# Prologue rework: the RMS statistics and scaling of x shared between ScalarE and VectorE, with staged release of the first transposes and earlier weight splits

A Trainium2 kernel in raw Bass, reviewed for correctness before it was run.

## The reference

~~~python
import jax, jax.numpy as jnp
from jax import lax
import numpy as np
D_MODEL = 2048
BATCH = 1
SEQ = 256
DEPTH = 1
RMS_EPS = 1e-6
ATTN_HEADS = 16
ATTN_HEAD_DIM = 128
Q_LORA = 512
KV_LORA = 256
IDX_HEADS = 16
IDX_DIM = 64
INDEX_TOPK = 256
Q_BLOCK = 128
SSM_EXPAND = 2
SSM_INNER = SSM_EXPAND * D_MODEL
SSM_HEAD_DIM = 64
SSM_HEADS = SSM_INNER // SSM_HEAD_DIM
SSM_GROUPS = 8
SSM_HEADS_PER_GROUP = SSM_HEADS // SSM_GROUPS
SSM_STATE = 128
SSM_CONV = 4
SSM_CONV_DIM = SSM_INNER + 2 * SSM_GROUPS * SSM_STATE
SSM_CHUNK = 256
PEER_HEADS = 8
PEER_NKEYS = 128
PEER_EXPERTS = PEER_NKEYS * PEER_NKEYS
PEER_KEY_DIM = 128
PEER_TOPK = 16
PEER_BLOCK = 128
IN_WIDTHS = (Q_LORA, KV_LORA, IDX_DIM, IDX_HEADS, SSM_INNER, SSM_CONV_DIM, SSM_HEADS, D_MODEL, D_MODEL)
IN_WIDTH = sum(IN_WIDTHS)
IN_OFFSETS = tuple(int(o) for o in np.cumsum(IN_WIDTHS)[:-1])
kernel_name = "hybrid_dsa_mamba2_peer_block"
def rms_norm(x, g):
    xf = x.astype(jnp.float32)
    y = xf * lax.rsqrt(jnp.mean(xf * xf, axis=-1, keepdims=True) + RMS_EPS)
    return (y * g.astype(jnp.float32)).astype(x.dtype)
def to_blocks(a, blk):
    b, s = a.shape[:2]
    return a.reshape(b, s // blk, blk, *a.shape[2:]).swapaxes(0, 1)
def from_blocks(a):
    nb, b, blk = a.shape[:3]
    return a.swapaxes(0, 1).reshape(b, nb * blk, *a.shape[3:])
def sparse_attention(q, k, v, q_idx, k_idx, w_idx):
    b, s = q.shape[:2]
    k_top = min(INDEX_TOPK, s // 4)
    n_blk = s // Q_BLOCK
    s_pos = jnp.arange(s)
    scale = ATTN_HEAD_DIM ** -0.5
    idx_scale = IDX_DIM ** -0.5
    def block(args):
        t0, qb, qib, wib = args
        t_pos = t0 + jnp.arange(Q_BLOCK)
        logits = jnp.einsum('bqhd,bsd->bqhs', qib, k_idx)
        score = jnp.einsum('bqhs,bqh->bqs', jax.nn.relu(logits), wib).astype(jnp.float32) * idx_scale
        causal = s_pos[None, :] <= t_pos[:, None]
        score = jnp.where(causal[None], score, -jnp.inf)
        _, sel = lax.top_k(score, k_top)
        kg = jax.vmap(lambda kk, ii: kk[ii])(k, sel)
        vg = jax.vmap(lambda vv, ii: vv[ii])(v, sel)
        att = jnp.einsum('bqhd,bqkhd->bqhk', qb, kg).astype(jnp.float32) * scale
        valid = sel <= t_pos[None, :, None]
        att = jnp.where(valid[:, :, None, :], att, -jnp.inf)
        p = jax.nn.softmax(att, axis=-1).astype(vg.dtype)
        return jnp.einsum('bqhk,bqkhd->bqhd', p, vg)
    t0s = jnp.arange(n_blk) * Q_BLOCK
    out = lax.map(block, (t0s, to_blocks(q, Q_BLOCK), to_blocks(q_idx, Q_BLOCK), to_blocks(w_idx, Q_BLOCK)))
    return from_blocks(out)
def ssd_scan(xs, dt, a_neg, bm, cm):
    b, s = xs.shape[:2]
    pad = (-s) % SSM_CHUNK
    n_c = (s + pad) // SSM_CHUNK
    def chunks(a):
        a = jnp.pad(a, [(0, 0), (0, pad)] + [(0, 0)] * (a.ndim - 2))
        return a.reshape(b, n_c, SSM_CHUNK, *a.shape[2:]).swapaxes(0, 1)
    causal = jnp.tril(jnp.ones((SSM_CHUNK, SSM_CHUNK), bool))
    def step(state, inp):
        xc, dtc, bc, cc = inp
        cum = jnp.cumsum(dtc * a_neg, axis=1)
        diff = cum[:, :, None, :] - cum[:, None, :, :]
        decay = jnp.exp(jnp.where(causal[None, :, :, None], diff, -jnp.inf))
        cb = jnp.repeat(jnp.einsum('btgn,bsgn->btsg', cc, bc), SSM_HEADS_PER_GROUP, axis=-1)
        y_intra = jnp.einsum('btsh,bshp->bthp', cb * decay * dtc[:, None, :, :], xc)
        ch = jnp.repeat(cc, SSM_HEADS_PER_GROUP, axis=2)
        bh = jnp.repeat(bc, SSM_HEADS_PER_GROUP, axis=2)
        y_inter = jnp.einsum('bthn,bhpn->bthp', ch, state) * jnp.exp(cum)[..., None]
        w_end = jnp.exp(cum[:, -1:, :] - cum) * dtc
        new_state = state * jnp.exp(cum[:, -1, :])[:, :, None, None] + jnp.einsum('bsh,bshn,bshp->bhpn', w_end, bh, xc)
        return new_state, y_intra + y_inter
    state0 = jnp.zeros((b, SSM_HEADS, SSM_HEAD_DIM, SSM_STATE), jnp.float32)
    _, y = lax.scan(step, state0, (chunks(xs), chunks(dt), chunks(bm), chunks(cm)))
    return y.swapaxes(0, 1).reshape(b, n_c * SSM_CHUNK, SSM_HEADS, SSM_HEAD_DIM)[:, :s]
def mamba2_mixer(z, xbc, dt_raw, conv_w, conv_b, dt_bias, a_log, d_skip, g_ssm):
    b, s = z.shape[:2]
    xbc = lax.conv_general_dilated(xbc, conv_w[:, None, :], window_strides=(1,), padding=[(SSM_CONV - 1, 0)],
                                   dimension_numbers=('NWC', 'WIO', 'NWC'), feature_group_count=SSM_CONV_DIM) + conv_b
    xbc = jax.nn.silu(xbc)
    xs, bm, cm = jnp.split(xbc, [SSM_INNER, SSM_INNER + SSM_GROUPS * SSM_STATE], axis=-1)
    xs = xs.reshape(b, s, SSM_HEADS, SSM_HEAD_DIM).astype(jnp.float32)
    bm = bm.reshape(b, s, SSM_GROUPS, SSM_STATE).astype(jnp.float32)
    cm = cm.reshape(b, s, SSM_GROUPS, SSM_STATE).astype(jnp.float32)
    dt = jax.nn.softplus(dt_raw.astype(jnp.float32) + dt_bias.astype(jnp.float32))
    a_neg = -jnp.exp(a_log.astype(jnp.float32))
    y = ssd_scan(xs, dt, a_neg, bm, cm)
    y = y + d_skip.astype(jnp.float32)[:, None] * xs
    y = y.reshape(b, s, SSM_INNER) * jax.nn.silu(z.astype(jnp.float32))
    yg = y.reshape(b, s, SSM_GROUPS, SSM_INNER // SSM_GROUPS)
    yg = yg * lax.rsqrt(jnp.mean(yg * yg, axis=-1, keepdims=True) + RMS_EPS)
    y = yg.reshape(b, s, SSM_INNER) * g_ssm.astype(jnp.float32)
    return y.astype(z.dtype)
def peer_ffn(h, w_peer_q, peer_keys, peer_u, peer_v):
    b, s, _ = h.shape
    q = (h @ w_peer_q).reshape(b, s, PEER_HEADS, 2, PEER_KEY_DIM)
    sc = jnp.einsum('bshcd,hckd->bshck', q, peer_keys).astype(jnp.float32)
    s1, i1 = lax.top_k(sc[..., 0, :], PEER_TOPK)
    s2, i2 = lax.top_k(sc[..., 1, :], PEER_TOPK)
    cand_s = (s1[..., :, None] + s2[..., None, :]).reshape(b, s, PEER_HEADS, PEER_TOPK * PEER_TOPK)
    cand_i = (i1[..., :, None] * PEER_NKEYS + i2[..., None, :]).reshape(b, s, PEER_HEADS, PEER_TOPK * PEER_TOPK)
    top_s, pos = lax.top_k(cand_s, PEER_TOPK)
    eid = jnp.take_along_axis(cand_i, pos, axis=-1)
    gate = jax.nn.softmax(top_s, axis=-1).astype(h.dtype)
    def block(args):
        hb, eb, gb = args
        u = peer_u[eb]
        act = jax.nn.gelu(jnp.einsum('bthkd,btd->bthk', u, hb), approximate=False)
        vv = peer_v[eb]
        return jnp.einsum('bthk,bthkd->btd', gb * act, vv)
    out = lax.map(block, (to_blocks(h, PEER_BLOCK), to_blocks(eid, PEER_BLOCK), to_blocks(gate, PEER_BLOCK)))
    return from_blocks(out)
def hybrid_layer(x, g_norm1, w_in, g_cq, g_ckv, w_uq, w_ukv, g_qn, g_kn, w_iq, w_o_attn,
                 conv_w, conv_b, dt_bias, a_log, d_skip, g_ssm, w_o_ssm, w_out,
                 g_norm2, w_peer_q, peer_keys, peer_u, peer_v):
    b, s, _ = x.shape
    h = rms_norm(x, g_norm1)
    proj = h @ w_in
    c_q, c_kv, k_idx, w_idx, z, xbc, dt_raw, gate_a, gate_b = jnp.split(proj, IN_OFFSETS, axis=-1)
    cq = rms_norm(c_q, g_cq)
    ckv = rms_norm(c_kv, g_ckv)
    q = rms_norm((cq @ w_uq).reshape(b, s, ATTN_HEADS, ATTN_HEAD_DIM), g_qn)
    kv = (ckv @ w_ukv).reshape(b, s, ATTN_HEADS, 2 * ATTN_HEAD_DIM)
    k = rms_norm(kv[..., :ATTN_HEAD_DIM], g_kn)
    v = kv[..., ATTN_HEAD_DIM:]
    q_idx = (cq @ w_iq).reshape(b, s, IDX_HEADS, IDX_DIM)
    attn = sparse_attention(q, k, v, q_idx, k_idx, w_idx * IDX_HEADS ** -0.5)
    y_a = attn.reshape(b, s, ATTN_HEADS * ATTN_HEAD_DIM) @ w_o_attn
    y_b = mamba2_mixer(z, xbc, dt_raw, conv_w, conv_b, dt_bias, a_log, d_skip, g_ssm) @ w_o_ssm
    mixed = jax.nn.sigmoid(gate_a) * y_a + jax.nn.sigmoid(gate_b) * y_b
    x = x + mixed @ w_out
    x = x + peer_ffn(rms_norm(x, g_norm2), w_peer_q, peer_keys, peer_u, peer_v)
    return x
def setup_inputs(seed: int = 0) -> dict:
    key = jax.random.key(seed)
    ks = jax.random.split(key, 26)
    L = DEPTH
    f32 = jnp.float32
    def nrm(k, shape, fan_in):
        return jax.random.normal(k, shape, f32) * (fan_in ** -0.5)
    def gain(k, n):
        return 1.0 + 0.02 * jax.random.normal(k, (L, n), f32)
    dt0 = jnp.exp(jax.random.uniform(ks[13], (L, SSM_HEADS), f32, minval=float(np.log(1e-3)), maxval=float(np.log(1e-1))))
    return {
        "x": jax.random.normal(ks[0], (BATCH, SEQ, D_MODEL), f32),
        "g_norm1": gain(ks[1], D_MODEL),
        "w_in": nrm(ks[2], (L, D_MODEL, IN_WIDTH), D_MODEL),
        "g_cq": gain(ks[3], Q_LORA),
        "g_ckv": gain(ks[4], KV_LORA),
        "w_uq": nrm(ks[5], (L, Q_LORA, ATTN_HEADS * ATTN_HEAD_DIM), Q_LORA),
        "w_ukv": nrm(ks[6], (L, KV_LORA, ATTN_HEADS * 2 * ATTN_HEAD_DIM), KV_LORA),
        "g_qn": gain(ks[7], ATTN_HEAD_DIM),
        "g_kn": gain(ks[8], ATTN_HEAD_DIM),
        "w_iq": nrm(ks[9], (L, Q_LORA, IDX_HEADS * IDX_DIM), Q_LORA),
        "w_o_attn": nrm(ks[10], (L, ATTN_HEADS * ATTN_HEAD_DIM, D_MODEL), ATTN_HEADS * ATTN_HEAD_DIM),
        "conv_w": nrm(ks[11], (L, SSM_CONV, SSM_CONV_DIM), SSM_CONV),
        "conv_b": 0.02 * jax.random.normal(ks[12], (L, SSM_CONV_DIM), f32),
        "dt_bias": dt0 + jnp.log(-jnp.expm1(-dt0)),
        "a_log": jnp.log(jax.random.uniform(ks[14], (L, SSM_HEADS), f32, minval=1.0, maxval=16.0)),
        "d_skip": 1.0 + 0.1 * jax.random.normal(ks[15], (L, SSM_HEADS), f32),
        "g_ssm": gain(ks[16], SSM_INNER),
        "w_o_ssm": nrm(ks[17], (L, SSM_INNER, D_MODEL), SSM_INNER),
        "w_out": nrm(ks[18], (L, D_MODEL, D_MODEL), D_MODEL),
        "g_norm2": gain(ks[19], D_MODEL),
        "w_peer_q": nrm(ks[20], (L, D_MODEL, PEER_HEADS * 2 * PEER_KEY_DIM), D_MODEL),
        "peer_keys": nrm(ks[21], (L, PEER_HEADS, 2, PEER_NKEYS, PEER_KEY_DIM), PEER_KEY_DIM),
        "peer_u": nrm(ks[22], (L, PEER_EXPERTS, D_MODEL), D_MODEL),
        "peer_v": nrm(ks[23], (L, PEER_EXPERTS, D_MODEL), PEER_HEADS),
    }
def reference(x, g_norm1, w_in, g_cq, g_ckv, w_uq, w_ukv, g_qn, g_kn, w_iq, w_o_attn,
              conv_w, conv_b, dt_bias, a_log, d_skip, g_ssm, w_o_ssm, w_out,
              g_norm2, w_peer_q, peer_keys, peer_u, peer_v):
    for layer in range(DEPTH):
        x = hybrid_layer(x, g_norm1[layer], w_in[layer], g_cq[layer], g_ckv[layer], w_uq[layer], w_ukv[layer],
                         g_qn[layer], g_kn[layer], w_iq[layer], w_o_attn[layer],
                         conv_w[layer], conv_b[layer], dt_bias[layer], a_log[layer], d_skip[layer], g_ssm[layer],
                         w_o_ssm[layer], w_out[layer], g_norm2[layer], w_peer_q[layer], peer_keys[layer],
                         peer_u[layer], peer_v[layer])
    return x
_drawn_inputs = setup_inputs
def setup_inputs(seed=0):
    import zlib
    import numpy as np
    out = dict(_drawn_inputs(seed))
    spreads = {}
    factors = {'g_cq': 3.142,
     'g_ckv': 5.605,
     'g_qn': 6.281,
     'g_kn': 7.519,
     'g_ssm': 16.726,
     'conv_b': 3.958,
     'g_norm2': 7.468}
    for name, (base, spread) in spreads.items():
        noise = np.random.default_rng([zlib.crc32(name.encode()), seed]).standard_normal(out[name].shape)
        drawn = base * np.exp(spread * noise) if base else spread * noise
        out[name] = __import__('jax').numpy.asarray(drawn.astype(out[name].dtype))
    for name, factor in factors.items():
        out[name] = (out[name] * factor).astype(out[name].dtype)
    return out
~~~

## The kernel before

This version passed the check below.

Parts that the change does not touch are left out, as marked.

~~~python
from contextlib import ExitStack
import concourse.bass as bass
from concourse import mybir
ALU = mybir.AluOpType
ACT = mybir.ActivationFunctionType
AX = mybir.AxisListType
F32 = mybir.dt.float32
F32R = mybir.dt.float32r
I32 = mybir.dt.int32
U32 = mybir.dt.uint32
P = 128
BANK = 512
PIECE_KC = 2
RING = 4
AHEAD = RING - 1
U_RING = 4
V_RING = 8
GROUP = 32
NEG = -1.0e30
FAR = 3.0e38
TAKEN = -3.4e38
EPS = 1e-6
RSQRT_MAGIC = float(0x5F3759DF)
# ... lines 24 to 42 left out
def hybrid_block(nc, x, g_norm1, w_in, g_cq, g_ckv, w_uq, w_ukv, g_qn, g_kn, w_iq, w_o_attn,
                 conv_w, conv_b, dt_bias, a_log, d_skip, g_ssm, w_o_ssm, w_out,
                 g_norm2, w_peer_q, peer_keys, peer_u, peer_v, out):
    T, D = x.shape[1], x.shape[2]
    NT = T // P
    KC = D // P
    QL, KVL = g_cq.shape[1], g_ckv.shape[1]
    HD = g_qn.shape[1]
    HEADS = w_uq.shape[2] // HD
    IDXH = 16
    IDXD = w_iq.shape[2] // IDXH
    TOPK = T // 4
    SH = dt_bias.shape[1]
    INNER = g_ssm.shape[1]
    SG = 8
    GH = SH // SG
    SHD = INNER // SH
    CONVD = conv_w.shape[2]
    CC = CONVD // P
    XC = INNER // P
    TAPS = conv_w.shape[1]
    PH = peer_keys.shape[1]
    NK = peer_keys.shape[3]
    PK = 16
# ... lines 67 to 76 left out
    KP = KC // PIECE_KC
# ... lines 78 to 81 left out
    J = 4
    J_P = 2 + 2 + KP
    n_ya = n_attn + (J - 1) * J_P + 4
    n_ssm = n_ya + 4 * KP
    YA_EARLY = 2 * (J - 1)
    YA_ORDER = [(b, k) for ks in (range(YA_EARLY), range(YA_EARLY, KP)) for b in range(2) for k in ks]
    YA_ORDER += [(b, k) for b in (2, 3) for k in range(KP)]
    G_P = 4 * KP
# ... lines 90 to 115 left out
    COLS = 5 * CC + KC + XC + (QL + KVL) // P + 2 + KC
# ... lines 117 to 201 left out
    cum_dram = nc.dram_tensor("cum_dram", (SG, GH * T), F32, kind="Internal").ap()
    UNITS = NT * PH
# ... lines 204 to 254 left out
    with ExitStack() as ctx:
        def sem(name):
            return ctx.enter_context(nc.semaphore(name))
        acc = [ctx.enter_context(nc.psum_tensor(f"acc{i}", [P, 2, BANK], F32)) for i in "AB"]
        A, B = acc
        small = ctx.enter_context(nc.psum_tensor("small", [P, 2, BANK], F32))
        pair_d = ctx.enter_context(nc.psum_tensor("pair_d", [P, 2, BANK], F32))
# ... lines 262 to 311 left out
        y_full = sem("y_full")
        y_taken = sem("y_taken")
        y_gated = sem("y_gated")
        y_squared = sem("y_squared")
        yn_ready = sem("yn_ready")
        yb_ready = sem("yb_ready")
        gated_a = sem("gated_a")
        mixed = sem("mixed")
        rstd2_ready = sem("rstd2_ready")
        late_landed = [sem(f"late_landed{i}") for i in range(3)]
        x1_squared = sem("x1_squared")
        h2_ready = sem("h2_ready")
        unit_ids = sem("unit_ids")
        top_ready = sem("top_ready")
        gate_exp = sem("gate_exp")
        u_landed = [sem(f"u_landed{i}") for i in range(U_RING)]
        v_landed = [sem(f"v_landed{i}") for i in range(V_RING)]
        u_free = sem("u_free")
        v_free = sem("v_free")
        v_ids = sem("v_ids")
        shared = sem("shared")
        gelued = sem("gelued")
        weighed = sem("weighed")
        scaled = sem("scaled")
        merged = sem("merged")
        summed = sem("summed")
        stored = sem("stored")
        U_turn_x = 1
        S0_dve = 1 + 8
        U_first = 9
        U_idx = U_first + 4
        U_cum = U_idx + IDXH
        U_attn = U_cum + 1
        J_AD = 3
        J_U, J_ACT, J_DVE = 12, 4, 8
        sf_act_j, sf_dve_j = IDXH, U_first + 4 + 1
        U_ssm = U_attn + J * J_U
        G_U, G_ACT, G_DVE = 4, 2, 2
        sf_act_g, sf_dve_g = sf_act_j + J * J_ACT, sf_dve_j + J * J_DVE
        U_late = U_ssm + SG * G_U
        sf_act_l, sf_dve_l = sf_act_g + SG * G_ACT, sf_dve_g + SG * G_DVE
        T_j = 8 + 3
        T_g = T_j + J * 2
        T_l = T_g + SG * 2
        af_dve_j, af_act_j = 4, 2
        af_dve_y, af_act_y = af_dve_j + J * J_AD - 1, af_act_j + 3 * J
        af_dve_g, af_act_g = af_dve_y, af_act_y + 4
        af_dve_l, af_act_l = af_dve_g + 5 * SG, af_act_g + 2 * SG
        N_CONSTS = 3
        CQ_AT = (4, 5)
        BC0_AT = (4, 9, 14)
        POOL_SPLITS = KP + 3
        FIRST_TOP = KP
        TOP_TICKS = 6
        X1_AT = (4, 5)
        SCORES_AT = 0
        LEAD = PK + 3
        def top_units(u):
            return range(2 * u, 2 * u + 2) if u < 8 else range(0)
        V_IN_U = PK * (UNITS - 1)
        def v_ring(n):
# ... lines 373 to 387 left out
        class At:
            def __init__(self, k, index=0, per=0):
                self.k, self.index, self.per = k, index, per
            def plus(self, n):
                return At(self.k + n, self.index, self.per)
            def count(self, add=0):
                return self.index * self.per + (self.k + add) if self.per else self.k + add
            def landed(self):
                loads, per = self.k // RING + 1, self.per // RING
# ... lines 397 to 411 left out
        def _(sp):
            for t in range(NT):
                sp.dma_start(x_sb[:, t, :], x[0, t * P:(t + 1) * P, :]).then_inc(x_landed[t], 16)
            def piece(n, local, w, row0, col0, width=BANK):
                slot = local % RING
# ... lines 417 to 480 left out
        def _(pool):
# ... lines 482 to 505 left out
            for i, t in enumerate((tri, ones, ones)):
                pool.tensor_copy(cum_rhs0[:, i, :], t[:, :]).then_inc(consts, 1)
            taps = columns[:, 0:(TAPS + 1) * CC].rearrange("p (k c) -> p k c", c=CC)
            pool.wait_ge(small_free_dve, 1)
# ... lines 510 to 548 left out
            for d in range(4):
# ... lines 550 to 552 left out
                steps.wait()
                pool.tensor_tensor(ya[:, :, cols], ya[:, :, cols], yb[:, :, cols], ALU.add).then_inc(mixed, 1)
            pool.wait_ge(small_free_dve, sf_dve_l)
            pool.wait_ge(acc_free_dve, af_dve_l)
# ... lines 557 to 608 left out
        def _(act):
            def split(at):
                slot = at.k % RING
                act.wait_ge(raw_landed[slot], at.landed())
                if at.per or at.k >= RING:
                    act.wait_ge(w_used, at.count(1 - RING))
                w = width_of(at)
                act.activation(w_hi[:, slot, :, 0:w], w_raw[:, slot, :, 0:w], ACT.Copy).then_inc(hi_split, 1)
            def tick(at):
                if at.per or at.k + AHEAD < n_all:
                    split(at.plus(AHEAD))
            def full(u):
                act.wait_ge(small_full, u + 1)
            def turn_hi(u, bank, dst, gain, first):
                full(u)
                for i in range(2):
                    ins = act.activation(dst[:, first + i, :], small[:, bank, i * T:(i + 1) * T], ACT.Copy,
                                         scale=1.0 if gain is None else gain[:, first + i:first + i + 1])
                ins.then_inc(turned_hi, 1)
            def vec(i, row, v):
                n = v.shape[0]
                act.dma_start(rows[row:row + n, i, :], v).then_inc(rows_landed, 16)
            def by_rows(v):
                return v.rearrange("a (c p) -> (a c) p", p=P)
            taps = conv_w[0].rearrange("k (c p) -> (k c) p", p=P)
            vec(0, 0, taps[0:2 * CC, :])
            vec(1, 0, taps[2 * CC:4 * CC, :])
            row = 0
            for v in (conv_b, g_norm1, g_ssm, g_cq, g_ckv, g_qn, g_kn, g_norm2):
                vec(2, row, by_rows(v))
                row += v.shape[1] // P
            act.wait_ge(consts, N_CONSTS)
            act.activation(ss[:, 15:16], ones[:, 0:1], ACT.Square)
            act.wait_ge(x_landed[1], 16)
            act.activation(x_junk2[:, :], x_sb[:, 1, :], ACT.Square, accum_out=ss[:, 1:2]).then_inc(x_squared, 1)
            act.wait_ge(x_rstd, 1)
            act.activation(x_sb[:, 1, :], x_sb[:, 1, :], ACT.Copy, scale=rstd[:, 1:2]).then_inc(xn_ready, 1)
            def x1_turn(r):
                if r % 2 == 0:
                    d = r // 2
                    act.wait_ge(acc_free_dve, af_dve_l + d + 1)
                    for t in range(NT):
                        act.activation(sq2[:, t, :], x1[:, t, d * BANK:(d + 1) * BANK], ACT.Square,
                                       accum_out=ss[:, 8 + 4 * t + d:9 + 4 * t + d]).then_inc(x1_squared, 1)
                turn_hi(U_late + 12 + r, r % 2, q_act_hi, g2, 2 * r)
            g2 = columns[:, COLS - KC:COLS]
            g1 = columns[:, 5 * CC:5 * CC + KC]
            c_cqg = 5 * CC + KC + XC
            act.wait_ge(small_free_dve, 1)
            for r in range(2):
                turn_hi(U_turn_x + r, (U_turn_x + r) % 2, act_hi, g1, 2 * r)
            for n in range(AHEAD):
                split(At(n))
            for n in range(2 * KP + 4):
                tick(At(n))
                if n + 2 < KP:
                    turn_hi(U_turn_x + n + 2, (U_turn_x + n) % 2, act_hi, g1, 2 * (n + 2))
                if n == KP - 1:
                    done(act, At(n))
                    for t in range(NT):
                        act.activation(sq_flat[:, t * BANK:t * BANK + QL], A[:, t, 0:QL], ACT.Square,
                                       accum_out=ss[:, t:t + 1]).then_inc(squared, 1)
                if n - KP in CQ_AT:
                    r = CQ_AT.index(n - KP)
                    turn_hi(U_first + r, (U_first + r) % 2, cqt_hi, columns[:, c_cqg:c_cqg + 4], 2 * r)
                if n == 2 * KP - 1:
                    done(act, At(n))
                    act.wait_ge(acc_free_dve, 1)
                    for t in range(NT):
                        act.activation(sq_flat[:, t * BANK:t * BANK + KVL], B[:, t, 0:KVL], ACT.Square,
                                       accum_out=ss[:, t:t + 1]).then_inc(squared, 1)
                if n == n_idx:
                    act.wait_ge(sp_in, 1)
                    act.activation(sp[:, 2, :], sp[:, 1, :], ACT.Exp).then_inc(sp_exp, 1)
                    act.wait_ge(steps_landed, 48)
                    act.activation(sp[:, 7, 0:SH], steps_bc[:, 1, :], ACT.Exp).then_inc(sp_exp, 1)
                if n in (n_idx + 1, n_idx + 3):
                    b = (n - n_idx) // 2
                    done(act, At(n))
                    act.activation(qi_hi[:, 4 * b:4 * b + 4, :].rearrange("p c t -> p (c t)"),
                                   (A, pair_d)[b][:, :, :].rearrange("p b n -> p (b n)"),
                                   ACT.Copy).then_inc(acc_free_act, 1)
                if n == n_idx + 2:
                    turn_hi(U_first + 2, U_first % 2, ckvt_hi, columns[:, c_cqg + 4:c_cqg + 6], 0)
            for h in range(IDXH):
# ... lines 694 to 698 left out
                if h == 13:
                    act.wait_ge(da_ready, 1)
                    act.activation(da_split[:, 0:2, :], sp[:, 6, :].rearrange("p (t h) -> p t h", t=NT),
                                   ACT.Copy).then_inc(da_hi, 1)
                if h in BC0_AT:
                    tick(At(n_bc0 + BC0_AT.index(h)))
            def bias_bc(first, ready):
                act.wait_ge(conv_g_ready, ready)
                for c in range(4):
                    o = bc_t[:, c, :] if isinstance(first, int) else bc_t[:, bass.ds(first + c, 1), :].rearrange("p c t -> p (c t)")
                    act.activation(o, chan(pair_d, c), ACT.Identity, bias=conv_g[:, TAPS, c:c + 1],
                                   scale=conv_g[:, TAPS - 1, c:c + 1]).then_inc(conv_biased, 1)
            for k in range(len(BC0_AT), KP):
                tick(At(n_bc0 + k))
# ... lines 713 to 717 left out
            def trip(j, last=False):
# ... lines 719 to 723 left out
                queries = q_raw[:, :, :, :].rearrange("p t h d -> p (t h d)")
                act.activation(queries, B[:, :, :].rearrange("p t n -> p (t n)"), ACT.Copy).then_inc(acc_free_act, 1)
                act.wait_ge(acc_free_dve, j * J_AD + (af_dve_j - 1))
                act.wait_ge(acc_free_act, j * 3 + (af_act_j + 1))
                act.activation(sq_flat[:, :], queries, ACT.Square).then_inc(squared, 1)
                for k in range(2):
                    tick(at(2 + k))
                    done(act, at(2 + k))
                    ps = (A if k == 0 else B)[:, :, :].rearrange("p t (h n) -> p t h n", h=2)
                    for t in range(NT):
                        if k == 0 and t == 0:
                            act.wait_ge(sq_used, j * 2 + 1)
                        act.activation(sq[:, 4 * t + 2 * k:4 * t + 2 * k + 2, :], ps[:, t, :, 0:HD],
                                       ACT.Square).then_inc(squared, 1)
                    act.activation(kv_raw[:, :, 2 * k:2 * k + 2, :].rearrange("p t h d -> p t (h d)"),
                                   (A if k == 0 else B)[:, :, :], ACT.Copy).then_inc(acc_free_act, 1)
                for k, (dst, gain) in enumerate(((q_t, q_gain), (q_t, q_gain), (k_t, k_gain), (k_t, k_gain))):
                    if k % 2 == 0:
# ... lines 742 to 744 left out
                    act.activation(dst[:, 2 * (k % 2):2 * (k % 2) + 2, :].rearrange("p h t -> p (h t)"),
                                   small[:, k % 2, :], ACT.Copy, scale=gain).then_inc(small_free_act, 1)
                for h in range(4):
                    if h % 2 == 0:
                        tick(at(8 + h // 2))
                    act.wait_ge(masked, j * 4 + (h + 1))
                    for t, (a, b) in enumerate(((0, P), (P, 3 * P))):
                        act.activation(prob[:, h, a:b], prob[:, h, a:b], ACT.Exp, bias=row_max[:, h, t:t + 1],
                                       accum_out=row_sum[:, h, t:t + 1]).then_inc(exped, 1)
                tick(at(10))
                tick(at(11))
                for r in range(2):
                    act.wait_ge(heads_full, j * 2 + (r + 1))
                    act.activation(attn_hi[:, bass.ds(j * 4 + 2 * r, 2), :].rearrange("p h t -> p (h t)"),
                                   A[:, r, :], ACT.Copy).then_inc(turned_hi, 1)
                if not last:
                    done(act, at(11))
# ... lines 762 to 767 left out
            for i, (b, k) in enumerate(YA_ORDER):
                if i >= J_P - 2:
                    tick(At(n_ya + i))
                if k == KP - 1:
                    done(act, At(n_ya + i))
                    act.activation(ya[:, :, b * BANK:(b + 1) * BANK], (pair_d, B, pair_d, A)[b][:, :, :],
                                   ACT.Copy).then_inc(acc_free_act, 1)
            act.wait_ge(cum_turned, 1)
            act.activation(cum_heads[:, :], pair_d[0:SH, 0, 0:T], ACT.Copy, scale=-1.0).then_inc(cum_copied, 1)
            act.wait_ge(cum_copied, 1)
            act.dma_start(cum_dram.rearrange("g (h t) -> (g h) t", h=GH), cum_heads[:, :]).then_inc(cum_stored, 16)
# ... lines 779 to 781 left out
            with act.Fori(0, SG) as g:
# ... lines 783 to 796 left out
                for c in range(4):
                    act.activation(x_ch[:, c, :], chan(B, c), ACT.Identity, bias=conv_g[:, TAPS, c:c + 1],
                                   scale=conv_g[:, TAPS - 1, c:c + 1]).then_inc(conv_biased, 1)
                act.wait_ge(group_ready, g * 4 + 4)
                for k in range(4):
# ... lines 802 to 809 left out
                for t in range(NT):
                    full(use(t))
                    act.activation(x_tok[:, t, :], small[:, t, :], ACT.Copy).then_inc(small_free_act, 1)
                for k in range(6, 8):
                    tick(at(KP + k))
# ... lines 815 to 817 left out
                for t in range(NT):
                    act.wait_ge(y_gated, g * NT + (t + 1))
                    act.activation(y_skip[:, t, :], z_act[:, t, :], ACT.Square,
                                   accum_out=ss[:, t:t + 1]).then_inc(y_squared, 1)
                for k in range(1, 6):
                    tick(at(2 * KP + k))
# ... lines 824 to 836 left out
            for n in range(4 * KP):
# ... lines 838 to 841 left out
                if b == 1 and k < 2:
                    for r in (2 * k, 2 * k + 1):
                        full(U_late + 8 + r)
                        act.activation(keys_t[:, 4 * r:4 * r + 4, :].rearrange("p c k -> p (c k)"),
                                       small[:, r % 2, :], ACT.Copy).then_inc(small_free_act, 1)
                if b and k in X1_AT:
                    x1_turn(2 * (b - 1) + X1_AT.index(k))
            def unit_softmax(u):
                act.wait_ge(top_ready, u + 1)
                act.activation(gate[:, u, :], pair_v[:, u % 8, :], ACT.Exp, bias=g_max[:, u:u + 1],
                               accum_out=g_sum[:, u:u + 1]).then_inc(gate_exp, 1)
            def spread_ids(u):
                act.wait_ge(unit_ids, u + 1)
# ... lines 855 to 859 left out
            def query_scores(b):
                for t in range(NT):
                    full(U_late + 20 + NT * b + t)
                    act.activation(sc[t][:, 4 * b:4 * b + 4, :].rearrange("p c k -> p (c k)"),
                                   small[:, t, :], ACT.Copy, scale=rstd[:, t:t + 1]).then_inc(small_free_act, 1)
            for n in range(4 * KP):
                b, k = n // KP, n % KP
# ... lines 867 to 877 left out
                if k == KP - 1:
                    done(act, At(n_pq + n))
                    act.activation(qp[:, b % 2].rearrange("p c t -> p (c t)"),
                                   (A if b % 2 == 0 else B)[:, :, :].rearrange("p b n -> p (b n)"),
                                   ACT.Copy).then_inc(acc_free_act, 1)
            query_scores(3)
            def spread_blocks():
# ... lines 885 to 905 left out
            for g in range(4):
                lanes = slice(g * GROUP, (g + 1) * GROUP)
                act.activation(block_ident[lanes, :], ident[lanes, lanes], ACT.Copy)
            spread_gates(0)
            unit_softmax(1)
# ... lines 911 to 913 left out
        def _(dve):
            steps = Steps(dve, dve_step)
            def split(at):
                slot = at.k % RING
                dve.wait_ge(hi_split, at.count(1))
# ... lines 919 to 921 left out
            def tick(at):
                if at.per or at.k + AHEAD < n_all:
                    split(at.plus(AHEAD))
            def step(instruction):
                steps.mark(instruction)
                steps.wait()
            def rsqrt(n, width):
                v, y, a, i = rq_v[:, 0:n], rstd[:, 0:n], rq_a[:, 0:n], rq_i[:, 0:n]
                step(dve.tensor_scalar(v, ss[:, 0:n], 1.0 / width, EPS, ALU.mult, ALU.add))
                step(dve.tensor_scalar(i, v.bitcast(I32), 1, None, ALU.logical_shift_right))
                step(dve.tensor_scalar(y.bitcast(I32), i, -1.0, RSQRT_MAGIC, ALU.mult, ALU.add))
                for _ in range(3):
                    step(dve.scalar_tensor_tensor(a, y, -0.5, y, ALU.mult, ALU.mult))
                    step(dve.tensor_tensor(a, a, v, ALU.mult))
                    step(dve.scalar_tensor_tensor(y, a, 1.5, y, ALU.add, ALU.mult))
            RSQRT_STEPS = 3 + 3 * 3
            def conv_taps(acc_sb, ps, biased, first=None):
                dve.wait_ge(conv_biased, biased)
                for back in range(1, TAPS):
                    for c in range(4):
                        if first is None:
                            o = acc_sb[:, c, back:T]
                        else:
                            o = acc_sb[:, bass.ds(first + c, 1), back:T].rearrange("p c t -> p (c t)")
                        ins = dve.scalar_tensor_tensor(o, chan(ps, c)[:, 0:T - back],
                                                       conv_g[:, TAPS - 1 - back, c:c + 1], o, ALU.mult, ALU.add)
                        if back < TAPS - 1:
                            steps.mark(ins)
                    if back < TAPS - 1:
                        steps.wait()
                ins.then_inc(acc_free_dve, 1)
            CONV_STEPS = 4 * (TAPS - 2)
            def turn_lo(count, bank, hi, lo, gain, first):
                dve.wait_ge(turned_hi, count)
                for i in range(2):
                    ins = dve.scalar_tensor_tensor(
                        lo[:, first + i, :], small[:, bank, i * T:(i + 1) * T],
                        1.0 if gain is None else gain[:, first + i:first + i + 1],
                        hi[:, first + i, :].bitcast(F32), ALU.mult, ALU.subtract)
                ins.then_inc(small_free_dve, 1)
            dve.wait_ge(x_landed[0], 16)
            step(dve.tensor_tensor_reduce(x_junk[:, :], x_sb[:, 0, :], x_sb[:, 0, :], 1.0, 0.0, ALU.mult,
                                          ALU.add, ss[:, 0:1]))
            dve.wait_ge(x_squared, 1)
            rsqrt(NT, D)
            dve.sem_inc(x_rstd, 1)
            dve.tensor_scalar(x_sb[:, 0, :], x_sb[:, 0, :], rstd[:, 0:1], None, ALU.mult).then_inc(xn_ready, 1)
            dve.wait_ge(small_full, 1)
            dve.tensor_copy(columns[:, :], small[:, 0, 0:COLS]).then_inc(small_free_dve, 1)
            dve.wait_ge(small_free_dve, 1)
            g1 = columns[:, 5 * CC:5 * CC + KC]
            c_cqg = 5 * CC + KC + XC
            for r in range(2):
                turn_lo(r + 1, (U_turn_x + r) % 2, act_hi, act_lo, g1, 2 * r)
            for n in range(AHEAD):
                split(At(n))
            for n in range(2 * KP + 1):
                tick(At(n))
                if n + 2 < KP:
                    turn_lo(n + 2 + 1, (U_turn_x + n) % 2, act_hi, act_lo, g1, 2 * (n + 2))
                if n == KP - 1:
                    dve.wait_ge(squared, NT)
                    rsqrt(NT, QL)
                    for t in range(NT):
                        ins = dve.tensor_scalar(cqn[:, t, :], A[:, t, 0:QL], rstd[:, t:t + 1], None, ALU.mult)
                    ins.then_inc(acc_free_dve, 1)
                if n - KP in CQ_AT:
                    r = CQ_AT.index(n - KP)
                    turn_lo(8 + r + 1, (U_first + r) % 2, cqt_hi, cqt_lo, columns[:, c_cqg:c_cqg + 4], 2 * r)
                if n == 2 * KP - 1:
                    dve.wait_ge(squared, 2 * NT)
                    rsqrt(NT, KVL)
                    for t in range(NT):
                        dve.tensor_scalar(ckvn[:, t, :], B[:, t, 0:KVL], rstd[:, t:t + 1], None, ALU.mult)
                    for t in range(NT):
                        dve.tensor_copy(kidx2[:, t], B[:, t, KVL:KVL + IDXD].unsqueeze(1).broadcast_to([P, 2, IDXD]))
                    for t in range(NT):
                        ins = dve.tensor_scalar(widx[:, t, :], B[:, t, KVL + IDXD:KVL + IDXD + IDXH],
                                                IDXH ** -0.5 * IDXD ** -0.5, None, ALU.mult)
                    ins.then_inc(acc_free_dve, 1)
                    dve.wait_ge(steps_landed, 48)
                    for t in range(NT):
                        steps.mark(dve.tensor_tensor(sp[:, 0, t * SH:(t + 1) * SH], B[:, t, IN2 - SH:IN2], steps_bc[:, 0, :], ALU.add))
                    steps.wait()
                    dve.tensor_scalar(sp[:, 1, :], sp[:, 0, :], -1.0, None, ALU.mult).then_inc(acc_free_dve, 1)
                    dve.wait_ge(acc_free_dve, 3)
                    dve.tensor_tensor(sp[:, 1, :], sp[:, 1, :], sp[:, 0, :], ALU.min).then_inc(sp_in, 1)
            for b in range(2):
# ... lines 1010 to 1015 left out
                if b == 0:
                    dve.wait_ge(small_full, U_first + 4)
                    step(dve.tensor_copy(ki_hi[:, :], small[:, (U_first + 3) % 2, 0:T]))
                    dve.tensor_tensor(ki_lo[:, :], small[:, (U_first + 3) % 2, 0:T], ki_hi[:, :].bitcast(F32),
                                      ALU.subtract).then_inc(small_free_dve, 1)
                    turn_lo(11, U_first % 2, ckvt_hi, ckvt_lo, columns[:, c_cqg + 4:c_cqg + 6], 0)
            def softplus(h):
                if h == 0:
                    dve.wait_ge(sp_exp, 2)
                    step(dve.tensor_scalar(sp[:, 3, :], sp[:, 2, :], 2.0, None, ALU.add))
                    step(dve.reciprocal(sp[:, 3, :], sp[:, 3, :]))
                    step(dve.tensor_tensor(sp[:, 3, :], sp[:, 3, :], sp[:, 2, :], ALU.mult))
                if h == 1:
                    step(dve.tensor_tensor(sp[:, 4, :], sp[:, 3, :], sp[:, 3, :], ALU.mult))
                    step(dve.tensor_scalar(sp[:, 5, :], sp[:, 4, :], 1.0 / 17, None, ALU.mult))
                if 2 <= h <= 8:
                    step(dve.scalar_tensor_tensor(sp[:, 5, :], sp[:, 5, :], 1.0 / (19 - 2 * h), sp[:, 4, :],
                                                  ALU.add, ALU.mult))
                if h == 9:
# ... lines 1035 to 1060 left out
            dve.wait_ge(relu_used, IDXH)
            dve.wait_ge(consts, N_CONSTS)
            step(dve.tensor_tensor(score[:, :, :], score[:, :, :], causal[:, :, :], ALU.min))
            for t in range(NT):
# ... lines 1065 to 1079 left out
            def trip(j, last=False):
# ... lines 1081 to 1086 left out
                dve.wait_ge(squared, j * 5 + (2 * NT + 1))
                dve.tensor_reduce(ss[:, 0:8], sq[:, :, :], AX.X, ALU.add).then_inc(sq_used, 1)
                tick(at(2))
                tick(at(3))
                dve.wait_ge(squared, j * 5 + (2 * NT + 5))
                dve.tensor_reduce(ss[:, 8:16], sq[:, :, :], AX.X, ALU.add).then_inc(sq_used, 1)
                dve.wait_ge(sq_used, j * 2 + 2)
                rsqrt(16, HD)
# ... lines 1095 to 1149 left out
            with dve.Fori(0, SG) as g:
# ... lines 1151 to 1153 left out
                def delays(first, n):
                    for i in range(first, first + n):
                        dve.scalar_tensor_tensor(mix_t[:, i, 0:2 * P], cum_row[:, i, :], per_head_g[:, 0, i:i + 1],
                                                 past[:, 0:2 * P], ALU.add, ALU.min)
                        dve.scalar_tensor_tensor(mix_t[:, i, 2 * P:3 * P], cum_row[:, i, P:2 * P],
                                                 per_head_g[:, 1, i:i + 1], past[:, 2 * P:3 * P],
                                                 ALU.add, ALU.min).then_inc(delayed, 1)
                for k in range(KP):
                    tick(at(k))
# ... lines 1163 to 1188 left out
                for t in range(NT):
                    dve.wait_ge(skip_ready, g * NT + (t + 1))
                    dve.tensor_tensor(y_skip[:, t, :], y_skip[:, t, :], pair_d[:, t, :], ALU.add).then_inc(y_taken, 1)
                for t in range(NT):
                    dve.wait_ge(y_taken, g * NT + (t + 1))
# ... lines 1194 to 1208 left out
                for d in range(4):
# ... lines 1210 to 1213 left out
                    dve.tensor_tensor(yb[:, :, d * BANK:(d + 1) * BANK], yb[:, :, d * BANK:(d + 1) * BANK],
                                      ps[:, :, :], ALU.add).then_inc(acc_free_dve, 1)
                    if d < 2:
                        tick(at(3 * KP + 2 * d + 3))
# ... lines 1218 to 1222 left out
            for n in range(4 * KP):
# ... lines 1224 to 1229 left out
                if k == KP - 1:
# ... lines 1231 to 1234 left out
                    dve.tensor_tensor(x1[:, :, cols], x1[:, :, cols], (A, B)[b % 2][:, :, :],
                                      ALU.add).then_inc(acc_free_dve, 1)
            def top_experts(units, between):
                t, h, n = units[0] // PH, units[0] % PH, len(units)
# ... lines 1239 to 1290 left out
                dve.scalar_tensor_tensor(eid[:, all_units, :], part[:, 0, 0:n, :], float(NK), part[:, 1, 0:n, :],
                                         ALU.mult, ALU.add).then_inc(unit_ids, n)
            def some_dots(u, first, n):
                for k in range(first, first + n):
# ... lines 1295 to 1317 left out
            def merge_first():
                dve.wait_ge(v_free, 4 * PH)
                for i, ps in enumerate((A, B)):
                    cols = x1[:, 0, i * 2 * BANK:(i + 1) * 2 * BANK]
                    dve.tensor_tensor(cols, cols, ps[:, :, :].rearrange("p b n -> p (b n)"),
                                      ALU.add).then_inc(merged, 1)
            def merge_last():
                for c in range(4):
                    dve.wait_ge(summed, c + 1)
                    cols = x1[:, 1, c * BANK:(c + 1) * BANK]
                    dve.tensor_tensor(cols, cols, (small, pair_d)[c // 2][:, c % 2, :], ALU.add).then_inc(merged, 1)
            def next_tick():
                if ticked[0] < 4 * KP:
# ... lines 1331 to 1394 left out
        def _(pe):
# ... lines 1396 to 1405 left out
                            ah, al = hi[:, kc + i, :], lo[:, kc + i, :]
                            pe.matmul(o, wh, ah, start=start and c % 2 == 0, stop=False, skip_group_check=True)
                            pe.matmul(o, wh, al, start=False, stop=False, skip_group_check=True)
                            ins = pe.matmul(o, wl, ah, start=False, stop=stop, skip_group_check=True)
                    else:
                        for t in range(NT):
                            o = acc_out[:, t, 0:width]
                            wh, wl = w_hi[:, slot, i, 0:width], w_lo[:, slot, i, 0:width]
                            ah, al = hi[:, kc + i, t * P:(t + 1) * P], lo[:, kc + i, t * P:(t + 1) * P]
                            pe.matmul(o, ah, wh, start=start, stop=False)
                            pe.matmul(o, ah, wl, start=False, stop=False)
                            ins = pe.matmul(o, al, wh, start=False, stop=stop)
                ins.then_inc(w_used, 1)
            def pieces(at, which, width, acc_out, channels=False):
                for k in which:
                    piece(at.plus(k), width, acc_out, act_hi, act_lo, PIECE_KC * k, k == 0, k == KP - 1, channels)
            def transpose_to(out, in_, n=P):
                return pe.transpose(out, in_, ident[0:n, 0:n])
            def turn(bank, src, first):
                for i in range(2):
                    for t in range(NT):
                        ins = transpose_to(small[:, bank, i * T + t * P:i * T + (t + 1) * P],
                                           src[:, t, (first + i) * P:(first + i + 1) * P])
                ins.then_inc(small_full, 1)
            pe.wait_ge(rows_landed, 10 * 16)
            pe.wait_ge(consts, N_CONSTS)
            transpose_to(small[:, 0, 0:2 * CC], rows[0:2 * CC, 0, :], 2 * CC)
            transpose_to(small[:, 0, 2 * CC:4 * CC], rows[0:2 * CC, 1, :], 2 * CC)
            n_vec = COLS - 4 * CC
            transpose_to(small[:, 0, 4 * CC:COLS], rows[0:n_vec, 2, :], n_vec).then_inc(small_full, 1)
            pe.wait_ge(xn_ready, NT)
            def turn_x(r):
                if r >= 1:
                    pe.wait_ge(small_free_dve, r)
                turn((U_turn_x + r) % 2, x_sb, 2 * r)
            turn_x(0)
            turn_x(1)
            for k in range(KP):
                pe.wait_ge(small_free_dve, U_turn_x + k + 1)
                pieces(At(0), range(k, k + 1), QL, A)
                if k + 2 < KP:
                    turn_x(k + 2)
            for k in range(KP):
                pieces(At(KP), range(k, k + 1), IN2, B)
                if k in CQ_AT:
                    if k == CQ_AT[0]:
                        pe.wait_ge(acc_free_dve, 1)
                    r = CQ_AT.index(k)
                    turn((U_first + r) % 2, cqn, 2 * r)
            pe.wait_ge(small_free_dve, S0_dve + 2)
            for b, o in ((0, A), (1, pair_d)):
                for k in range(2):
                    if b == 1 and k == 1:
                        pe.wait_ge(acc_free_dve, 3)
                        turn((U_first + 2) % 2, ckvn, 0)
                        for t in range(NT):
                            ins = transpose_to(small[:, (U_first + 3) % 2, t * P:(t + 1) * P],
                                               kidx2[:, t].rearrange("p a d -> p (a d)"))
                        ins.then_inc(small_full, 1)
                    piece(At(n_idx + 2 * b + k), BANK, o, cqt_hi, cqt_lo, 2 * k, k == 0, k == 1, True)
            pe.wait_ge(small_free_dve, S0_dve + 4)
            def bc0(k):
                pieces(At(n_bc0), range(k, k + 1), BANK, pair_d, True)
            for h in range(IDXH):
                half = slice(IDXD * (h % 2), IDXD * (h % 2) + IDXD)
                if h % (IDXH // 2) == 0:
                    pe.wait_ge(qi_split, h // (IDXH // 2) + 1)
                if h >= 2:
                    pe.wait_ge(small_free_act, h - 1)
                for t in range(NT):
                    o = small[:, (U_idx + h) % 2, t * T:(t + 1) * T]
# ... lines 1477 to 1717 left out
_INS = ["x", "g_norm1", "w_in", "g_cq", "g_ckv", "w_uq", "w_ukv", "g_qn", "g_kn", "w_iq", "w_o_attn",
        "conv_w", "conv_b", "dt_bias", "a_log", "d_skip", "g_ssm", "w_o_ssm", "w_out",
        "g_norm2", "w_peer_q", "peer_keys", "peer_u", "peer_v"]
_OUTS = [((1, 256, 2048), "float32")]
def kernel(**inputs):
# ... lines 1723 to 1728 left out
    for name in _INS:
        a = _np.ascontiguousarray(inputs[name])
        arrays[f"in_{name}_dram"] = a
        args.append(nc.dram_tensor(f"in_{name}_dram", a.shape, _mybir.dt.from_np(a.dtype), kind="ExternalInput").ap())
    for i, (shape, dtype) in enumerate(_OUTS):
        dt = _mybir.dt.from_np(_np.dtype(dtype))
        args.append(nc.dram_tensor(f"out_{i}_dram", shape, dt, kind="ExternalOutput").ap())
# ... lines 1736 to 1740 left out
~~~

## The change

The prologue should let TensorE start transposing x sooner. The sum of squares of row tile 1 is halved between ScalarE and VectorE. The first 512 columns of both row tiles are scaled first, so that two transposes can run while the remaining columns are still being scaled. The first two weight pieces are split on ScalarE while it would otherwise wait for the reciprocal root, and VectorE does its first low split before the first turns.

~~~diff
--- before.py
+++ after.py
@@ -338,8 +338,9 @@
         stored = sem("stored")
         U_turn_x = 1
         S0_dve = 1 + 8
         U_first = 9
+        X_FIRST = 4 * P
         U_idx = U_first + 4
         U_cum = U_idx + IDXH
         U_attn = U_cum + 1
         J_AD = 3
@@ -636,14 +637,14 @@
             row = 0
             for v in (conv_b, g_norm1, g_ssm, g_cq, g_ckv, g_qn, g_kn, g_norm2):
                 vec(2, row, by_rows(v))
                 row += v.shape[1] // P
-            act.wait_ge(consts, N_CONSTS)
-            act.activation(ss[:, 15:16], ones[:, 0:1], ACT.Square)
             act.wait_ge(x_landed[1], 16)
-            act.activation(x_junk2[:, :], x_sb[:, 1, :], ACT.Square, accum_out=ss[:, 1:2]).then_inc(x_squared, 1)
+            act.activation(x_junk2[:, 0:D // 2], x_sb[:, 1, 0:D // 2], ACT.Square, accum_out=ss[:, 1:2]).then_inc(x_squared, 1)
+            for n in range(2):
+                split(At(n))
             act.wait_ge(x_rstd, 1)
-            act.activation(x_sb[:, 1, :], x_sb[:, 1, :], ACT.Copy, scale=rstd[:, 1:2]).then_inc(xn_ready, 1)
+            act.activation(x_sb[:, 1, X_FIRST:D], x_sb[:, 1, X_FIRST:D], ACT.Copy, scale=rstd[:, 1:2]).then_inc(xn_ready, 1)
             def x1_turn(r):
                 if r % 2 == 0:
                     d = r // 2
                     act.wait_ge(acc_free_dve, af_dve_l + d + 1)
@@ -656,9 +657,9 @@
             c_cqg = 5 * CC + KC + XC
             act.wait_ge(small_free_dve, 1)
             for r in range(2):
                 turn_hi(U_turn_x + r, (U_turn_x + r) % 2, act_hi, g1, 2 * r)
-            for n in range(AHEAD):
+            for n in range(2, AHEAD):
                 split(At(n))
             for n in range(2 * KP + 4):
                 tick(At(n))
                 if n + 2 < KP:
@@ -961,20 +962,28 @@
                 ins.then_inc(small_free_dve, 1)
             dve.wait_ge(x_landed[0], 16)
             step(dve.tensor_tensor_reduce(x_junk[:, :], x_sb[:, 0, :], x_sb[:, 0, :], 1.0, 0.0, ALU.mult,
                                           ALU.add, ss[:, 0:1]))
+            dve.wait_ge(x_landed[1], 16)
+            step(dve.tensor_tensor_reduce(x_junk2[:, D // 2:D], x_sb[:, 1, D // 2:D], x_sb[:, 1, D // 2:D], 1.0, 0.0,
+                                          ALU.mult, ALU.add, ss[:, 2:3]))
             dve.wait_ge(x_squared, 1)
+            step(dve.tensor_tensor(ss[:, 1:2], ss[:, 1:2], ss[:, 2:3], ALU.add))
             rsqrt(NT, D)
             dve.sem_inc(x_rstd, 1)
-            dve.tensor_scalar(x_sb[:, 0, :], x_sb[:, 0, :], rstd[:, 0:1], None, ALU.mult).then_inc(xn_ready, 1)
+            for t in range(NT):
+                ins = dve.tensor_scalar(x_sb[:, t, 0:X_FIRST], x_sb[:, t, 0:X_FIRST], rstd[:, t:t + 1], None, ALU.mult)
+            ins.then_inc(xn_ready, 1)
             dve.wait_ge(small_full, 1)
             dve.tensor_copy(columns[:, :], small[:, 0, 0:COLS]).then_inc(small_free_dve, 1)
             dve.wait_ge(small_free_dve, 1)
             g1 = columns[:, 5 * CC:5 * CC + KC]
             c_cqg = 5 * CC + KC + XC
+            split(At(0))
             for r in range(2):
                 turn_lo(r + 1, (U_turn_x + r) % 2, act_hi, act_lo, g1, 2 * r)
-            for n in range(AHEAD):
+            dve.tensor_scalar(x_sb[:, 0, X_FIRST:D], x_sb[:, 0, X_FIRST:D], rstd[:, 0:1], None, ALU.mult).then_inc(xn_ready, 1)
+            for n in range(1, AHEAD):
                 split(At(n))
             for n in range(2 * KP + 1):
                 tick(At(n))
                 if n + 2 < KP:
@@ -1432,9 +1441,9 @@
             transpose_to(small[:, 0, 0:2 * CC], rows[0:2 * CC, 0, :], 2 * CC)
             transpose_to(small[:, 0, 2 * CC:4 * CC], rows[0:2 * CC, 1, :], 2 * CC)
             n_vec = COLS - 4 * CC
             transpose_to(small[:, 0, 4 * CC:COLS], rows[0:n_vec, 2, :], n_vec).then_inc(small_full, 1)
-            pe.wait_ge(xn_ready, NT)
+            pe.wait_ge(xn_ready, 1)
             def turn_x(r):
                 if r >= 1:
                     pe.wait_ge(small_free_dve, r)
                 turn((U_turn_x + r) % 2, x_sb, 2 * r)
@@ -1442,8 +1451,10 @@
             turn_x(1)
             for k in range(KP):
                 pe.wait_ge(small_free_dve, U_turn_x + k + 1)
                 pieces(At(0), range(k, k + 1), QL, A)
+                if k == 0:
+                    pe.wait_ge(xn_ready, 1 + NT)
                 if k + 2 < KP:
                     turn_x(k + 2)
             for k in range(KP):
                 pieces(At(KP), range(k, k + 1), IN2, B)
~~~

## The check

The check is the build for the chip, then a run in the instruction-level simulator with its race detector on. The run must end, and the outputs must be finite and agree with the reference within bounds. The ways it can end:

A. it passes
B. a data race: two accesses to the same memory (SBUF, PSUM or DRAM) that nothing orders, a PSUM bank conflict among them
C. a semaphore race: a wait that different increments can meet, or an increment or clear that is not ordered with a wait and can change what the wait sees
D. deadlock or hang: instructions wait on each other for ever, whether the build finds the cycle, the simulator stops, or the run times out
E. NaN or inf turns up in an output or on the way
F. wrong values: finite, but they differ from the reference by more than the check allows
G. a read of memory that was never written or still holds another tile's data, or an access out of bounds
H. the build refuses the kernel: no space, an operand or instruction that the hardware rules do not allow, or a check of the builder such as low-precision accumulation
I. the chip stops the program with an error

## The review, before the run

**`xn_ready`, the riskiest place.** Three increments now exist:
- ScalarE, after scaling `x_sb[:, 1, X_FIRST:D]`.
- VectorE, after scaling `x_sb[:, t, 0:X_FIRST]` for both t.
- VectorE, after `x_sb[:, 0, X_FIRST:D]`.

TensorE first does `pe.wait_ge(xn_ready, 1)`, then `turn_x(0)` and `turn_x(1)`. These read columns 0 to 511 of both tiles, which is exactly what VectorE's first increment publishes.

ScalarE's increment goes to the same semaphore. Both engines are released by `dve.sem_inc(x_rstd, 1)`, and nothing orders ScalarE's Copy against VectorE's two `tensor_scalar` calls. So either increment can take the count from 0 to 1.

If ScalarE's comes first, TensorE transposes columns that VectorE has not scaled, or is scaling at that moment. The old wait was for `NT` = 2, the full total, so order did not matter. The new wait asks for one of two unordered increments.

By estimate VectorE comes first. It has two 512-column fp32 operations, under about 1 µs together. ScalarE has 1536 columns at 0.833 ns each plus fixed cost, about 1.5 µs, and may be held longer by its two splits. Values would then be right, but timing is not an order. A detector that asks which increment can meet a wait should object here. Separate semaphores for the two engines would close it.

**The second wait.** `pe.wait_ge(xn_ready, 1 + NT)` asks for 3, the full total, before `turn_x(2)` reads column 512 onward. VectorE's last increment follows `turn_lo`, which waits on ScalarE's `turned_hi`, so it comes after ScalarE's increment. Safe.

**Deadlock.**
- `turn_x(1)` needs `small_free_dve` ≥ 1, from the `columns` copy.
- Piece 0 needs `small_free_dve` ≥ 2 and the low split of slot 0. VectorE does `split(At(0))` before the turns, and ScalarE has already done high splits 0 and 1.
- VectorE's third `xn_ready` increment needs only `turned_hi` 2, fed by `turn_x(1)`, which TensorE issues before the wait for 3.

There is no cycle.

**`hi_split`.** Only ScalarE increments it, still in the order 0, 1, 2. VectorE splits 0, then 1 and 2. The counts match.

**`ss` and `x_squared`.** ScalarE writes column 1 and VectorE writes column 2. VectorE waits for `x_squared`, adds in a stepped operation, then `rsqrt(NT, D)` reads columns 0 and 1. The halves cover columns 0–1023 and 1024–2047 once each. Numerics are unchanged apart from summation order.

**In-place `x_sb`.** VectorE writes tile 1 columns 0–511 after `x_squared`, so ScalarE's Square has finished reading. ScalarE writes 512–2047 after `x_rstd`, which follows VectorE's stepped reduction over 1024–2047. The write ranges are disjoint and cover both tiles.

**`rstd`.** The next `rsqrt` waits for `squared` from ScalarE, which comes later in ScalarE's order than its read of `rstd[:, 1:2]`. Safe.

**Removed `consts` wait and dummy Square.** ScalarE's later reads of pool constants follow `small_full`, and TensorE waited for `consts` before its first transpose. `ss[:, 15:16]` is written again by `tensor_reduce` before `rsqrt(16, HD)` reads it.

**PSUM `small`.** Turn 0 uses bank 1. Turn 1 uses bank 0, after the `columns` copy. Turn 2 reuses bank 1 after `turn_lo` 0. This is unchanged.

**Junk buffers.** The allocations of `x_junk` and `x_junk2` are not shown. If either shared bytes with `w_hi`, the early ScalarE splits would race with VectorE's junk writes. Nothing shown suggests that, but it cannot be closed.

**Build.** Operand forms match earlier ones, and no space is added.

**Least trust:** `pe.wait_ge(xn_ready, 1)` with two independent producers. If the detector reports by memory, the same flaw appears as VectorE's write to `x_sb` against TensorE's read. If it follows only the observed order, the version may pass.

Chances: A 13%, B 15%, C 66%, D 2%, E 0.5%, F 1.5%, G 1%, H 0.5%, I 0.5%.

Forecast: C.

## The result

The version failed with a semaphore race.

~~~text
SemaphoreRace: PE (I-8459) waits for semaphore $124 xn_ready >= 1, which can be met by Activation (I-3780) (incremented it to 1) and also by DVE (I-5779) (incremented it to 2): on hardware the wait may pass after either.
~~~

## The repair

A later version passed the same check. Against the failing version:

~~~diff
--- before.py
+++ after.py
@@ -273,18 +273,19 @@
         x_landed = [sem(f"x_landed{t}") for t in range(NT)]
         steps_landed = sem("steps_landed")
         consts = sem("consts")
         pool_step = sem("pool_step")
         dve_step = sem("dve_step")
         dve_passed = sem("dve_passed")
         pool_passed = sem("pool_passed")
         x_squared = sem("x_squared")
         x_rstd = sem("x_rstd")
+        xn_first = sem("xn_first")
         xn_ready = sem("xn_ready")
         squared = sem("squared")
         sp_in = sem("sp_in")
         sp_exp = sem("sp_exp")
         qi_split = sem("qi_split")
         da_ready = sem("da_ready")
         da_hi = sem("da_hi")
         da_lo = sem("da_lo")
         relu_used = sem("relu_used")
@@ -966,19 +967,19 @@
             dve.wait_ge(x_landed[1], 16)
             step(dve.tensor_tensor_reduce(x_junk2[:, D // 2:D], x_sb[:, 1, D // 2:D], x_sb[:, 1, D // 2:D], 1.0, 0.0,
                                           ALU.mult, ALU.add, ss[:, 2:3]))
             dve.wait_ge(x_squared, 1)
             step(dve.tensor_tensor(ss[:, 1:2], ss[:, 1:2], ss[:, 2:3], ALU.add))
             rsqrt(NT, D)
             dve.sem_inc(x_rstd, 1)
             for t in range(NT):
                 ins = dve.tensor_scalar(x_sb[:, t, 0:X_FIRST], x_sb[:, t, 0:X_FIRST], rstd[:, t:t + 1], None, ALU.mult)
-            ins.then_inc(xn_ready, 1)
+            ins.then_inc(xn_first, 1)
             dve.wait_ge(small_full, 1)
             dve.tensor_copy(columns[:, :], small[:, 0, 0:COLS]).then_inc(small_free_dve, 1)
             dve.wait_ge(small_free_dve, 1)
             g1 = columns[:, 5 * CC:5 * CC + KC]
             c_cqg = 5 * CC + KC + XC
             split(At(0))
             for r in range(2):
                 turn_lo(r + 1, (U_turn_x + r) % 2, act_hi, act_lo, g1, 2 * r)
             dve.tensor_scalar(x_sb[:, 0, X_FIRST:D], x_sb[:, 0, X_FIRST:D], rstd[:, 0:1], None, ALU.mult).then_inc(xn_ready, 1)
@@ -1436,30 +1437,30 @@
                         ins = transpose_to(small[:, bank, i * T + t * P:i * T + (t + 1) * P],
                                            src[:, t, (first + i) * P:(first + i + 1) * P])
                 ins.then_inc(small_full, 1)
             pe.wait_ge(rows_landed, 10 * 16)
             pe.wait_ge(consts, N_CONSTS)
             transpose_to(small[:, 0, 0:2 * CC], rows[0:2 * CC, 0, :], 2 * CC)
             transpose_to(small[:, 0, 2 * CC:4 * CC], rows[0:2 * CC, 1, :], 2 * CC)
             n_vec = COLS - 4 * CC
             transpose_to(small[:, 0, 4 * CC:COLS], rows[0:n_vec, 2, :], n_vec).then_inc(small_full, 1)
-            pe.wait_ge(xn_ready, 1)
+            pe.wait_ge(xn_first, 1)
             def turn_x(r):
                 if r >= 1:
                     pe.wait_ge(small_free_dve, r)
                 turn((U_turn_x + r) % 2, x_sb, 2 * r)
             turn_x(0)
             turn_x(1)
             for k in range(KP):
                 pe.wait_ge(small_free_dve, U_turn_x + k + 1)
                 pieces(At(0), range(k, k + 1), QL, A)
                 if k == 0:
-                    pe.wait_ge(xn_ready, 1 + NT)
+                    pe.wait_ge(xn_ready, NT)
                 if k + 2 < KP:
                     turn_x(k + 2)
             for k in range(KP):
                 pieces(At(KP), range(k, k + 1), IN2, B)
                 if k in CQ_AT:
                     if k == CQ_AT[0]:
                         pe.wait_ge(acc_free_dve, 1)
                     r = CQ_AT.index(k)
                     turn((U_first + r) % 2, cqn, 2 * r)
~~~

## Which parts matter

Each of these was run through the same check:

- only the part of the repair at lines 282 to 282 (from `xn_ready = sem("xn_ready")`) of the failing version: failed with a semaphore race, as before
- only the part of the repair at lines 1456 to 1456 (from `pe.wait_ge(xn_ready, 1 + NT)`) of the failing version: failed with a semaphore race, as before
- the repair without its part at lines 975 to 975 (from `ins.then_inc(xn_ready, 1)`) of the failing version: deadlocked ("DeadlockException: Deadlock detected! / simulate(): machine quiescent with 41 timeline(s) still parked — deadlock: /   core 0 I-1047: parked on SemWait { wait: SyncWait { sync_type: semaphore, id: 105, ant_name: Some("lo_split"), wait_mode: sem_ge_imm, wait_value: Some(20), wait_reg: None }, receive_overhead_ns: 8 }")
- the repair without its part at lines 1445 to 1445 (from `pe.wait_ge(xn_ready, 1)`) of the failing version: failed with a data race ("RaceCondition: Single-core race (core 0) / READ(x_sb_98) without proper synchronization with prior op WRITE(x_sb_98) which is DVE instruction #18, but this READ is only synchronized with DVE instructions through #17. / Prior Instruction I-5778 : DVE TensorScalarPtr out=[dt.float32@x_sb_98_set:[[4096, 128], [1, 512]]] in=[dt.float32@x_sb_98_set:[[4096, 128], [1, 512]], dt.float32@rstd_62_set:[[16, 128], [1, 1]]] op0=AluOpType.mult reverse0=False op1=AluOpType.bypass reverse1=False apply_transpose=False is_tensor_scalar_addr=False is_scalar_tensor_tensor=F")
- the repair without its part at lines 1456 to 1456 (from `pe.wait_ge(xn_ready, 1 + NT)`) of the failing version: deadlocked ("DeadlockException: Deadlock detected! / simulate(): machine quiescent with 19 timeline(s) still parked — deadlock: /   core 0 I-1047: parked on SemWait { wait: SyncWait { sync_type: semaphore, id: 105, ant_name: Some("lo_split"), wait_mode: sem_ge_imm, wait_value: Some(20), wait_reg: None }, receive_overhead_ns: 8 }")

## Why

**The cause.** One semaphore, `xn_ready`, has two producers that run independently, and the change lowered the wait on it below the full count.

- ScalarE increments it after scaling `x_sb[:, 1, X_FIRST:D]`.
- VectorE increments it after the loop that scales `x_sb[:, t, 0:X_FIRST]` for both row tiles.
- VectorE increments it again after scaling `x_sb[:, 0, X_FIRST:D]`.

TensorE waits `pe.wait_ge(xn_ready, 1)` and then runs `turn_x(0)`, which reads columns 0 to 255 of both row tiles. Of the two increments that can meet this wait, VectorE's first alone publishes those columns.

**How the message comes about.** ScalarE's scaling waits on `act.wait_ge(x_rstd, 1)`. VectorE raises that with `dve.sem_inc(x_rstd, 1)` and then starts its own scaling loop. From there nothing orders ScalarE's increment against VectorE's first one.

In the reported order, Activation takes the count to 1 and DVE takes it to 2, and either could reach 1 first. The third increment cannot meet this wait. It follows `turn_lo`, which waits for `turned_hi`, and that needs TensorE's own turns.

Before the change the wait was `NT` = 2 with exactly two increments. It meant "both done", whatever the order.

`turn_x(1)` is less exposed. It also waits for `small_free_dve` ≥ 1, which VectorE raises with its `columns` copy, later in its own order than the scaling loop.

**What removes it.** Three lines of the repair work together, with the new semaphore's declaration:

- `ins.then_inc(xn_first, 1)` gives VectorE's first stage its own semaphore.
- `pe.wait_ge(xn_first, 1)` can be met by that producer only.
- `pe.wait_ge(xn_ready, NT)` matches the two increments left on `xn_ready`, so it again asks for the full total.

This is a cure: the wait now names the write that TensorE needs.

**What the part runs show.**

- Without the part at 1445, `pe.wait_ge(xn_ready, 1)` stays while VectorE's first stage signals `xn_first`. The run reports a data race: a read of `x_sb` against a 512-wide DVE write. With ScalarE's increment as the only one that can pass the wait, the read is unordered. The semaphore race therefore stood for a real memory race.
- Without the part at 975, TensorE's wait for `xn_first` stands before `turn_x(0)` and no line increments `xn_first`. The run deadlocks.
- Without the part at 1456, TensorE waits for 3 after piece 0, but only two increments of `xn_ready` remain. The run deadlocks.
- The declaration alone, or the part at 1456 alone, leaves the semaphore race as it was.

**What is not at fault.** The halved sum of squares, the early splits, the dropped `consts` wait and the new `X_FIRST` are untouched by the repair, and the repaired version passes.

**Not settled.** The message does not show whether TensorE read unscaled data in the failing run. I-5779 is probably the scaling of tile 1: a part run gives I-5778 as a 512-wide scaling, but that was another build. Both deadlock messages name a waiter on `lo_split`; the link from it back to TensorE is inferred.

## On a chip

It could do harm on a chip when ScalarE's increment lands first: TensorE could then transpose columns of x that VectorE has not finished scaling, and the input projections built on them would be wrong with no error raised. This rests on the code, on the data race in the part run, and on the Trainium skill's page "Trainium Architecture — The Big Picture", which says the engines run in parallel and synchronise only through semaphores.

## The review in hindsight

The review forecast C and named the right wait. The deciding step was to list the producers of `xn_ready` and compare the new threshold with the total: "The new wait asks for one of two unordered increments." It also foresaw the memory form of the same flaw, "VectorE's write to `x_sb` against TensorE's read", which one part run then reported. Its remedy was separate semaphores for the two engines. The repair is close to it: it moves VectorE's first stage to a semaphore of its own, while `xn_ready` stays shared by both engines and is waited on in full.

One step was weak: "By estimate VectorE comes first." The message gives Activation as the increment to 1 and DVE as the increment to 2, the opposite order. The review rightly did not rest the forecast on that estimate.

It also treated both early turns alike. `pe.wait_ge(small_free_dve, r)` with r = 1 already places `turn_x(1)` behind VectorE's scaling loop, so the exposure is `turn_x(0)`.

## What to carry to other kernels

When a wait is lowered from the full count to a partial one, list every engine that increments the semaphore. A partial count stands for a particular write only if the count cannot be reached without that write's increment or an increment ordered after that write, as the `columns` copy's is here. Give each early stage its own semaphore, and lower the later wait by the increments that moved away: here, leaving out either the moved increment or the new total gave a deadlock. An estimate of which engine finishes first is not an order.
